# A change to a kernel

A Trainium2 kernel in raw Bass. Each change is traced through the code before it is run; then its result is given, and at the end why.

## The inputs

From the reference program:

~~~python
D_MODEL = 1024
BATCH = 1
SEQ = 512
DEPTH = 1
DEC_BATCH = 1
DEC_SEQ = 32
PAST_LEN = 256
CHUNK = 64
D_CONV = D_MODEL // 2
CONV_A_W = 3
D_SSD = D_MODEL // 2
SSD_HEAD_DIM = 64
SSD_HEADS = D_SSD // SSD_HEAD_DIM
SSD_GROUPS = 2
SSD_HPG = SSD_HEADS // SSD_GROUPS
SSD_STATE = 128
SSD_CONV_W = 4
XBC_DIM = D_SSD + 2 * SSD_GROUPS * SSD_STATE
IN_SIZES = (D_CONV, D_CONV, D_CONV, D_SSD, XBC_DIM, SSD_HEADS)
IN_DIM = sum(IN_SIZES)
D_MIX = D_CONV + D_SSD
N_MEM = 256
MEM_HEADS = 4
MEM_HEAD_DIM = D_MODEL // MEM_HEADS
D_ATT = MEM_HEADS * MEM_HEAD_DIM
PEER_HEADS = 8
N_KEYS = 128
N_EXPERTS = N_KEYS * N_KEYS
PEER_TOPK = 16
PEER_DK = 256
PEER_DK_HALF = PEER_DK // 2
PEER_BLOCK = 128
EPS = 1e-6
kernel_name = "hybrid_stream_conv_ssd_peer_step"
~~~

The reference program's inputs, by name, type and shape:

~~~text
x_prompt: float32 [1, 512, 1024]
x_sample: float32 [1, 32, 1024]
mem_prompt: float32 [1, 256, 1024]
cache_conv_a: float32 [1, 1, 2, 512]
cache_conv_ssd: float32 [1, 1, 3, 1024]
state_ssd: float32 [1, 1, 8, 64, 128]
cache_mem_k: float32 [1, 1, 256, 4, 256]
cache_mem_v: float32 [1, 1, 256, 4, 256]
ln_mix_w: float32 [1, 1024]
w_in: float32 [1, 1024, 3080]
conv_a_w: float32 [1, 3, 512]
conv_s_w: float32 [1, 4, 1024]
conv_s_b: float32 [1, 1024]
dt_bias: float32 [1, 8]
a_log: float32 [1, 8]
d_skip: float32 [1, 8]
ssd_norm_w: float32 [1, 512]
w_out: float32 [1, 1024, 1024]
ln_mem_w: float32 [1, 1024]
mem_norm_w: float32 [1, 1024]
w_mq: float32 [1, 1024, 1024]
w_mk: float32 [1, 1024, 1024]
w_mv: float32 [1, 1024, 1024]
w_mo: float32 [1, 1024, 1024]
ln_ffn_w: float32 [1, 1024]
w_pq: float32 [1, 1024, 2048]
sub_keys: float32 [1, 8, 2, 128, 128]
u_tab: float32 [1, 16384, 1024]
v_tab: float32 [1, 16384, 1024]
final_norm_w: float32 [1024]
~~~

## The kernel

This version passes the check below. Parts that the changes do not touch are left out, as marked.

~~~python
from contextlib import ExitStack
import numpy as np
import concourse.bass as bass
from concourse import mybir
ALU = mybir.AluOpType
ACT = mybir.ActivationFunctionType
AXX = mybir.AxisListType.X
F32 = mybir.dt.float32
U32 = mybir.dt.uint32
P = 128
D = 1024
DC = D // P
SEQ, SAM = 512, 32
NT = 5
NP = SEQ // P
DCONV, DSSD, XBC = 512, 512, 1024
HS, HP, NS = 8, 64, 128
NMEM, MH, MD = 256, 4, 256
PH, NK, TOPK = 8, 128, 16
EPS = 1e-6
NEG = -3.0e38
NB = 6
BW = 256
# ... lines 24 to 29 stand in the diff
TG = [[0, 1], [2, 3, 4]]
NG = [2 * P, 2 * P + SAM]
QP4 = TOPK // 4
A_STEPS = 2 * PH
def rows(t):
    return P if t < NP else SAM
def group(t):
    return int(t >= 2)
def dense(g):
    s = []
    if g == 0:
        s += [("const",)]
    s += [("norm", 0, t) for t in TG[g]]
    if g == 0:
        s += [("memn", 0), ("memn", 1)]
    s += [("in", g, b, m) for b in ("gc", "v", "gb", "x0") for m in range(4)]
    s += [("keep", g, "u"), ("keep", g, "x0")]
    s += [("ca", g, 0), ("ca", g, 1), ("in", g, "x1", 0), ("ca", g, 2), ("in", g, "x1", 1), ("ca", g, 3), ("cs", g, 0),
          ("in", g, "x1", 2), ("cs", g, 1), ("in", g, "x1", 3), ("dt", g), ("keep", g, "x1"), ("cs", g, 2)]
    z = [("z", g, q, t) for q in range(2) for t in TG[g]]
    for c in range(3, 8):
        s += z[:1] + [("cs", g, c)]
        z = z[1:]
    s += z
    kv = [("kv", kv, q, mt) for kv in range(2) for q in range(4) for mt in range(2)] if g == 0 else [("oc",)]
    for t in TG[g]:
        for part in ("s1", "s2", "s3", "s4"):
            s += [(part, t)] + kv[:2]
            kv = kv[2:]
        if t >= NP - 1:
            s += [("ho", t - NP + 1)]
# ... lines 61 to 79 left out
def mix():
    gather = [x for i in range(A_STEPS) for x in [("g", i, k) for k in range(4)] + [("r", i)]]
    gather.insert(gather.index(("g", PH, 3)) + 1, ("leave", 0))
    gather.insert(gather.index(("r", PH + 1)) + 1, ("final", 0))
    slots = [x for x in gather if x[0] == "g" and x[1] < A_STEPS - 2]
# ... lines 85 to 121 left out
        return [(("yt", seg[1]), "D")]
    if k == "a1":
        return [(("s", seg[1], hp), "A") for hp in range(2)]
    if k == "a2":
        return [(("pt", seg[1], q), "A") for q in range(2)] + [(("ot", seg[1], q), "A") for q in range(2)]
    return []
JOBS = [j for seg in DENSE0 + MIX for j in jobs_of(seg)]
SEQN = {k: n for n, (k, _) in enumerate(JOBS)}
OWNER = dict(JOBS)
ORD = {}
for _own in "AD":
    for _i, _k in enumerate(k for k, o in JOBS if o == _own):
        ORD[_k] = _i
ROOTS = [s for s in DENSE0 + MIX if s[0] in ("norm", "memn", "s4", "leave")] + [("leave", t) for t in range(1, NT)]
SCALED = [s for s in ROOTS if s[0] != "leave"]
BLOCKS = []
for _g in range(2):
    _l = TG[_g][-1]
    BLOCKS += [("w_in", c + BW * h, ("in", _g, b, 2 * h + 1))
               for b, c in (("gc", 512), ("v", 1024), ("gb", 0), ("x0", 2048), ("x1", 2560)) for h in range(2)]
    BLOCKS += [("w_in", 1536 + BW * q, ("z", _g, q, _l)) for q in range(2)]
    if _g == 0:
        BLOCKS += [(w, BW * q, ("kv", kv, q, 1)) for kv, w in enumerate(("w_mk", "w_mv")) for q in range(4)]
    BLOCKS += [("w_out", BW * q, ("o", _g, q, _l)) for q in range(4)]
# ... lines 146 to 151 stand in the diff
    ctx = ExitStack()
    with ctx:
        def sb(name, shape, dt=F32):
            return ctx.enter_context(nc.sbuf_tensor(name, shape, dt))
        def sem(name):
            return ctx.enter_context(nc.semaphore(name))
        X = sb("X", [P, NT, D])
        XN = sb("XN", [P, NT, D])
        ident = sb("ident", [P, P])
        tri = sb("tri", [P, P])
        stk = sb("stk", [P, P])
        EPSC = sb("EPSC", [P, 1])
        iota_i = sb("iota_i", [P, TOPK], mybir.dt.int32)
        iota = sb("iota", [P, TOPK])
        SMR = sb("SMR", [SM_ROWS, P])
        SMT = sb("SMT", [P, SM_ROWS])
        G_FFN = sb("G_FFN", [P, D])
        G_FIN = sb("G_FIN", [P, D])
        VB = sb("VB", [P, 3 * HS])
        IDX = sb("IDX", [P, NT * P], U32)
        OC = sb("OC", [P, 64])
        OCT = sb("OCT", [64, P])
        HU = sb("HU", [P, 4, 2])
        HX = sb("HX", [P, 8, 3])
# ... lines 176 to 185 left out
        BIG = sb("BIG", [P, 3 * DC * BW + 4096 + 2 * RA * D])
        PT_ = sb("PEER", [P, 2700])
        AR = sb("AR", [P, 15816])
        PSB = ctx.enter_context(nc.psum_tensor("PSB", [P, 8, 512], F32))
# ... lines 190 to 198 left out
        SCA = cut(BIG, 6144, 2, 2 * PH * NK)
        ring_a = cut(BIG, 10240, 2 * RA, D)
        UA, VA = ring_a[:, 0:RA], ring_a[:, RA:2 * RA]
        UB, VB_ = cut(BIG, 0, RB, D), ring_a
# ... lines 203 to 235 left out
        SCB = cut(AR, 8960, 3, 2 * PH * NK)
# ... lines 237 to 246 left out
        DG = take_(RD, P)
# ... lines 248 to 255 left out
        LGS = take_(PH, TOPK)
        LGF = LGS.rearrange("p h k -> p (h k)")
        GS = take_(2, PH)
        GE, GSUM, GR = take_(2, TOPK), take_(2), take_(2)
        HID, GH, WT = take_(2, TOPK), take_(2, TOPK), take_(2, TOPK)
        IU, IV = take_(2, TOPK, u=True), take_(2, TOPK, u=True)
        assert g_[0] <= 2700, g_[0]
        x_in = [sem(f"x_in{t}") for t in range(NT)]
        small_in, vec_in, mem_in, state_in, wdt_in = map(sem, "small_in vec_in mem_in state_in wdt_in".split())
        kv_in, sk_in, gain_in = map(sem, "kv_in sk_in gain_in".split())
        w_in = [sem(f"w_in{i}") for i in range(NW)]
        const_step, const_ok = sem("const_step"), sem("const_ok")
        pe_done = sem("pe_done")
        ev = {"A": sem("act_drained"), "D": sem("dve_drained")}
        act_step, dve_step = sem("act_step"), sem("dve_step")
        root_done = sem("root_done")
        xs_done = sem("xs_done")
        conv_done, silu_done, kept = sem("conv_done"), sem("silu_done"), sem("kept")
        oc_done, outs = sem("oc_done"), sem("outs")
        sp_nx, sp_e, sp_u, sp_l, ea_done, dta_done = map(sem, "sp_nx sp_e sp_u sp_l ea_done dta_done".split())
        da_done, dec_done, ex_done, le_done, m_done, xdt_done, xdd_done, h_done, y_done = map(
            sem, "da_done dec_done ex_done le_done m_done xdt_done xdd_done h_done y_done".split())
        ya_done, mx_done, p_done = map(sem, "ya_done mx_done p_done".split())
        topk_step, topk_done, topk_s_done, lg_done, exp_done, gr_done = map(
            sem, "topk_step topk_done topk_s_done lg_done exp_done gr_done".split())
        lgs_done, exps_done, gates_step, gates_done, sc_clear = map(
            sem, "lgs_done exps_done gates_step gates_done sc_clear".split())
# ... lines 283 to 290 stand in the diff
            s0 = (t - TG[group(t)][0]) * P
            return slice(s0 + (gap if t == NP else 0), s0 + (gap if t == NP else 0) + rows(t))
        def segs(g, hist):
            first = (slice(0, 256), slice(hist, hist + 256))
            if g == 0:
                return [first]
            s0 = 256 + {0: 2, 2: 4, 3: 6}[hist]
            return [first, (slice(256, 256 + SAM), slice(s0, s0 + SAM))]
        def wait_job(eng, key):
            eng.wait_ge(pe_done, SEQN[key] + 1)
        def wait_drained(eng, key):
            eng.wait_ge(ev[OWNER[key]], ORD[key] + 1)
        def bank_of(key):
            return PSB[:, 2 + SEQN[key] % NB, :]
        def bc(ap, shape):
            return ap.broadcast_to(shape)
        def u_row(i, s):
# ... lines 308 to 313 stand in the diff
            else:
                eng.wait_ge(inb[s % RB], (i - A_STEPS) * (16 * TOPK // RB) + 16 * (s // RB + 1))
        def load_block(sp, i):
            name, col, _ = BLOCKS[i]
            sp.dma_start(WB[:, i % NW], a[name][0, :, col:col + BW].rearrange("(c p) n -> p c n", p=P)).then_inc(w_in[i % NW], 16)
        block = ctx.enter_context(nc.Block())
        @block.sync
        def _(sp):
            xp = a["x_prompt"].rearrange("b (t p) d -> (b t) p d", p=P)
            sp.dma_start(X[:, 0, :], xp[0]).then_inc(x_in[0], 16)
            load_block(sp, 0)
            for name, r, pat in (("ln_mix_w", SM_MIX, "l (c p) -> (l c) p"), ("mem_norm_w", SM_MEMN, "l (c p) -> (l c) p"),
                                 ("ln_mem_w", SM_LMEM, "l (c p) -> (l c) p"), ("ssd_norm_w", SM_SSD, "l (c p) -> (l c) p"),
                                 ("conv_a_w", SM_CA, "l k (c p) -> (l k c) p"), ("conv_s_w", SM_CS, "l k (c p) -> (l k c) p"),
                                 ("conv_s_b", SM_CB, "l (c p) -> (l c) p"), ("cache_conv_a", SM_HA, "l b k (c p) -> (l b k c) p"),
                                 ("cache_conv_ssd", SM_HS, "l b k (c p) -> (l b k c) p")):
                src = a[name].rearrange(pat, p=P)
                sp.dma_start(SMR[r:r + src.shape[0], :], src).then_inc(small_in, 16)
            sp.dma_start(S0[:, :, :], a["state_ssd"].rearrange("l b (x h) p n -> (h p) (l b x) n", h=2)).then_inc(state_in, 16)
            sp.dma_start(X[:, 1, :], xp[1]).then_inc(x_in[1], 16)
            load_block(sp, 1)
            load_block(sp, 2)
            sp.dma_start(MEM, a["mem_prompt"].rearrange("b (t p) d -> p (b t) d", p=P)).then_inc(mem_in, 16)
            sp.dma_start(WDT[:, :, :], a["w_in"][0, :, 3072:3080].rearrange("(c p) n -> p c n", p=P)).then_inc(wdt_in, 16)
            for i, name in enumerate(("dt_bias", "a_log", "d_skip")):
                sp.dma_start(VB[:, i * HS:(i + 1) * HS], a[name].broadcast_to([P, HS])).then_inc(vec_in, 16)
            for i in range(NW, len(BLOCKS)):
                name, col, key = BLOCKS[i]
                if i == BLOCK_AT[("w_in", 1536, 0)]:
                    for t in range(2, NP):
                        sp.dma_start(X[:, t, :], xp[t]).then_inc(x_in[t], 16)
                    sp.dma_start(X[0:SAM, NP, :], a["x_sample"].rearrange("b p d -> (b p) d")).then_inc(x_in[NP], 16)
# ... lines 346 to 352 left out
                if i == BLOCK_AT[("w_mq", 2 * BW, 1)]:
# ... lines 354 to 360 left out
                    wait_job(sp, ("o", 1, 3, NP))
# ... lines 362 to 372 left out
            sp.wait_ge(xs_done, SCALED.index(("norm", 2, NP)) + 1)
            for q in range(1, 4):
                sp.dma_start(XN[q * SAM:(q + 1) * SAM, NP, :], XN[0:SAM, NP, :]).then_inc(relaid_x, 16)
            yp = o["y_prompt"].rearrange("b (t p) d -> (b t) p d", p=P)
            def leave(t):
                sp.wait_ge(y_norm, t + 1)
                dst = yp[t] if t < NP else o["y_sample"].rearrange("b p d -> (b p) d")
# ... lines 380 to 382 left out
            sp.wait_ge(topk_s_done, PH)
            for q in range(1, 4):
                sp.dma_start(IDX[q * SAM:(q + 1) * SAM, NP * P:NP * P + 32],
                             IDX[0:SAM, NP * P + 32 * q:NP * P + 32 * q + 32]).then_inc(relaid_i, 16)
# ... lines 387 to 394 left out
        def _(pool):
# ... lines 396 to 400 left out
            link(pool.memset(ident[:, :], 0.0))
            link(pool.affine_select(out=ident[:, :], in_=ident[:, :], compare_op=ALU.not_equal, fill=1.0, base=0,
# ... lines 403 to 413 left out
            link(pool.iota(iota_i[:, :], pattern=[[1, TOPK]], base=0, channel_multiplier=0))
            link(pool.tensor_copy(iota[:, :], iota_i[:, :]))
            link(pool.memset(HU[:, :, :], 0.0))
            link(pool.memset(HX[:, :, :], 0.0))
            link(pool.memset(E3[:, :], 0.0))
            pool.memset(DTV[:, :, :], 0.0).then_inc(const_ok, 1)
            utab = a["u_tab"].rearrange("l e d -> (l e) d")
            vtab = a["v_tab"].rearrange("l e d -> (l e) d")
            def fetch(dst, table, idx, arrived):
                pool.indirect_dma_start(out=dst, out_offset=None, in_=table,
                                        in_offset=bass.IndirectOffsetOnAxis(ap=idx, axis=0)).then_inc(arrived, 16)
            def take(buf, i, before):
                pool.sem_inc(pool_passed, 1)
                pool.tensor_copy(buf, IDX[:, bass.ds(i * TOPK, TOPK)]).then_inc(idx_copied, 1)
                pool.wait_ge(idx_copied, before + 1)
                pool.sem_inc(pool_passed, 1)
            def first_group(i):
                return isinstance(i, int) and i < A_STEPS
            def fetch_u(i, par, s):
                r = RA if first_group(i) else RB
                if not (isinstance(i, int) and (i == 0 or i == A_STEPS) and s < r):
                    pool.wait_ge(u_used, i * TOPK + (s - r + 1))
                    pool.sem_inc(pool_passed, 1)
                fetch(u_row(i, s), utab, IU[:, par, s:s + 1], (ua_in if first_group(i) else ub_in)[s % r])
# ... lines 438 to 447 stand in the diff
                if with_u:
                    if isinstance(i, int) and i >= NP * PH - 1:
                        pool.wait_ge(relaid_i, 48)
                    else:
                        pool.wait_ge(topk_done, i + 2)
                    take(IU[:, 1 - par, :], i + 1, 1 + 2 * i)
                take(IV[:, par, :], i, (2 + 2 * i) if with_u else (1 + 2 * i))
                for s in range(TOPK):
                    if with_u:
                        fetch_u(i + 1, 1 - par, s)
                    fetch_v(i, par, s)
            pool.wait_ge(outs, 16 * 2)
            pool.wait_ge(topk_done, 1)
            take(IU[:, 0, :], 0, 0)
            for s in range(TOPK):
                fetch_u(0, 0, s)
            for i in range(0, A_STEPS + 2):
                step(i, i % 2)
            with pool.Fori(A_STEPS // 2 + 1, NP * PH // 2 - 1) as j:
                step(2 * j, 0)
                step(2 * j + 1, 1)
            for i in range(NP * PH - 2, STEPS):
                step(i, i % 2, with_u=i + 1 < STEPS)
        @block.tensor
        def _(pe):
# ... lines 473 to 483 left out
            def transposes(key, parts, n=P):
                b = open_job(key)
                for c, src in enumerate(parts):
                    k = src.shape[0]
                    last = pe.transpose(b[0:n, c * P:c * P + k], src, ident[0:k, 0:k])
# ... lines 489 to 542 left out
            def s1(t):
# ... lines 544 to 549 left out
                for c in range(4):
                    last = pe.transpose(b[0:n, c * P:(c + 1) * P], XB[:, c, cs], ident[:, :])
                done(last)
                b = open_job(("tb", t))
                for k in range(2):
                    last = pe.transpose(b[0:n, k * P:(k + 1) * P], XB[:, 4 + k, cs], ident[:, :])
# ... lines 556 to 570 left out
            def s3(t):
                n, st, cs = rows(t), int(t == NP), loc(t, 3)
# ... lines 573 to 575 left out
                elif t == 0:
# ... lines 577 to 599 left out
            def ho(k):
                wait_drained(pe, ("st", NP - 1 + k))
# ... lines 602 to 612 left out
            def a1(t):
                g, n, st = group(t), rows(t), int(t == NP)
# ... lines 615 to 626 left out
            def a2(t):
                g, n, st = group(t), rows(t), int(t == NP)
# ... lines 629 to 638 left out
                        h = (4 * q + c) // 2
                        for mc in range(2):
                            last = pe.matmul(b[:, c * P:c * P + n], v[:, mc, (4 * q + c) * P:(4 * q + c + 1) * P],
                                             PT[:, 2 * h + mc, 0:n], start=(mc == 0), stop=(mc == 1))
                    done(last)
            def mo(g, q, t):
                if q == 0:
                    wait_drained(pe, ("ot", t, 1))
                token_major(("mo", g, q, t), use_block("w_mo", BW * q, g), rows(t), lambda c: QTg[g][:, c, loc(t)])
            def sk(g, q):
                pe.wait_ge(sk_in, 16 * (g + 1))
                transposes(("sk", g, q), [SK[:, 4 * q + j, :] for j in range(4)])
            def pq(g, m):
                if m == 0:
                    wait_drained(pe, ("xt", 2, TG[g][-1], 1))
                feature_major(("pq", g, m), use_block("w_pq", BW * (m // 2), g), m % 2, XTg[g], NG[g])
            def sc(t, b4):
                g, n = group(t), rows(t)
                if b4 == 0:
                    wait_drained(pe, ("pq", g, 15))
                    wait_drained(pe, ("sk", g, 3))
                b = open_job(("sc", t, b4))
                for j in range(4):
# ... lines 662 to 687 stand in the diff
            for seg in DENSE0 + MIX:
# ... lines 689 to 694 stand in the diff
                    combine(2 * j)
                    combine(2 * j + 1)
            open_tile(NP)
            combine(STEPS - 2)
            combine(STEPS - 1, close=True)
        @block.scalar
        def _(act):
            def begin(key):
                wait_job(act, key)
                return bank_of(key)
            def drained(ins):
                ins.then_inc(ev["A"], 1)
            nstep = [0]
            def link(ins):
                nstep[0] += 1
                ins.then_inc(act_step, 1)
                act.wait_ge(act_step, nstep[0])
            def root_mean_square(key, junk, x, n, width):
                col = ROOTS.index(key)
                link(act.activation(junk, x, ACT.Square, scale=width ** -0.5, accum_out=SS[0:n, col:col + 1]))
                act.activation(SS[0:n, col:col + 1], SS[0:n, col:col + 1], ACT.Sqrt, bias=EPSC[0:n, :]).then_inc(root_done, 1)
            def norm(ph, t):
                n, g = rows(t), group(t)
                if ph == 0:
# ... lines 719 to 721 left out
                root_mean_square(("norm", ph, t), XN[0:n, t, :], X[0:n, t, :], n, D)
# ... lines 723 to 765 left out
            def s2(t):
                n = rows(t)
                wait_drained(act, ("ac", t))
                for k in range(2):
                    b = begin(("ab", t, k)).rearrange("p (h l) -> p h l", h=4)
                    act.copy(E3[:, HS + 4 * k:HS + 4 * k + 4], b[:, :, n - 1])
                    for h in range(4):
                        hh = 4 * k + h
                        last = act.activation(LE[0:n, hh, 0:n], b[0:n, h, 0:n], ACT.Relu, bias=E3[0:n, hh:hh + 1], scale=-1.0)
                    drained(last)
                act.wait_ge(ev["A"], ORD[("ab", t, 1)] + 1)
                act.activation(LE[0:n, :, 0:n], LE[0:n, :, 0:n], ACT.Exp, scale=-1.0).then_inc(le_done, 1)
# ... lines 778 to 795 left out
            def a1(t):
# ... lines 797 to 799 left out
                for hp in range(2):
                    act.wait_ge(mx_done, 2 * t + hp + 1)
                    b = begin(("s", t, hp))
                    for h in range(2):
                        hh = 2 * hp + h
                        last = act.activation(PR[0:n, hh, :], b[0:n, h * NMEM:(h + 1) * NMEM], ACT.Exp,
                                              bias=MX[0:n, o4 + hh:o4 + hh + 1], scale=MD ** -0.5,
# ... lines 807 to 812 left out
                    drained(act.copy(PT[:, 4 * q:4 * q + 4, 0:n], b[:, :, 0:n]))
                for q in range(2):
                    b = begin(("ot", t, q)).rearrange("p (c m) -> p c m", c=4)
                    drained(act.copy(QTg[g][:, 4 * q:4 * q + 4, loc(t)], b[:, :, 0:n]))
            def sk(g, q):
                b = begin(("sk", g, q))
                drained(act.copy(SKT[:, 4 * q:4 * q + 4, :], b.rearrange("p (c m) -> p c m", c=4)))
            def pq(g, m):
                drained(act.copy(QPg[g][:, m, :], begin(("pq", g, m))[:, 0:NG[g]]))
            def sc(t, b4):
                if OWNER[("sc", t, b4)] == "D":
                    return
                if t == NP and b4 == 0:
                    act.wait_ge(sc_clear, 1)
                dst = SCA[:, t] if t < 2 else SCB[:, t - 2]
                b = begin(("sc", t, b4))
                drained(act.copy(dst[0:rows(t), b4 * 512:(b4 + 1) * 512], b[0:rows(t), :]))
            def gate_exp(i, par):
                act.wait_ge(lg_done, i + 1)
                act.activation(GE[:, par, :], GE[:, par, :], ACT.Exp, accum_out=GSUM[:, par:par + 1]).then_inc(exp_done, 1)
            def gelu(i, par):
                act.wait_ge(u_used, i * TOPK + TOPK)
                act.activation(GH[:, par, :], HID[:, par, :], ACT.Gelu).then_inc(gelu_done, 1)
            def diags(i, par, mat, s0=0, s1_=TOPK):
# ... lines 837 to 848 stand in the diff
                act.wait_ge(tile_out, t + 1)
                root_mean_square(("leave", t), XN[0:n, t, :], X[0:n, t, :], n, D)
            def quarter(i, k):
                if i == 0 and k == 0:
                    gate_exp(0, 0)
                    gate_exp(1, 1)
                if i >= 1:
                    diags(i - 1, (i - 1) % 2, ident[:, :], QP4 * k, QP4 * (k + 1))
            def rest(i):
                gelu(i, i % 2)
                gate_exp(i + 2, i % 2)
            act.wait_ge(const_ok, 1)
            does = {"norm": norm, "memn": memn, "in": in_, "dt": dt, "cs": cs, "z": z, "kv": kv, "s1": s1, "s2": s2, "s4": s4,
                    "ho": ho, "kt": kt, "q": q_, "a1": a1, "a2": a2, "sk": sk, "pq": pq, "sc": sc,
                    "g": quarter, "r": rest, "leave": leave}
            for seg in DENSE0 + MIX:
                if seg[0] in does:
                    does[seg[0]](*seg[1:])
            diags(A_STEPS - 1, 1, ident[:, :])
            leave(1)
            for t in range(2, NP):
                with act.Fori(t * PH // 2, (t + 1) * PH // 2 - (t == NP - 1)) as j:
                    for par in range(2):
                        gelu(2 * j + par, par)
                        gate_exp(2 * j + par + 2, par)
                        diags(2 * j + par, par, ident[:, :])
                if t < NP - 1:
                    leave(t)
            i = NP * PH - 2
            gelu(i, 0)
            diags(i, 0, ident[:, :])
            act.wait_ge(lgs_done, PH)
            act.activation(LGS, LGS, ACT.Exp).then_inc(exps_done, 1)
            gelu(i + 1, 1)
            diags(i + 1, 1, ident[:, :])
            leave(NP - 1)
            for par in range(2):
                gelu(i + 2 + par, par)
                diags(i + 2 + par, par, stk[:, :])
            leave(NP)
        @block.vector
        def _(dve):
# ... lines 891 to 905 left out
            def scaled_drain(key, dst, col, n):
                b = begin(key).rearrange("p (c m) -> p c m", c=4)[:, :, 0:n]
                drained(dve.tensor_tensor(dst, b, bc(SMT[:, col:col + 4].unsqueeze(2), [P, 4, n]), ALU.mult))
# ... lines 909 to 915 left out
            def norm(ph, t):
                n, g = rows(t), group(t)
                rs = inv_rms(("norm", ph, t), n)
                if ph == 2:
                    dve.wait_ge(gain_in, 32)
                    dve.scalar_tensor_tensor(out=XN[0:n, t, :], in0=X[0:n, t, :], scalar=rs, in1=G_FFN[0:n, :],
                                             op0=ALU.mult, op1=ALU.mult).then_inc(xs_done, 1)
                    return
                dve.tensor_scalar(XN[0:n, t, :], X[0:n, t, :], rs, None, ALU.mult).then_inc(xs_done, 1)
                for q in range(2):
                    scaled_drain(("xt", ph, t, q), XTg[g][:, 4 * q:4 * q + 4, loc(t)], (SM_MIX, SM_LMEM)[ph] + 4 * q, n)
            def memn(t):
                rs = inv_rms(("memn", t), P)
                dve.tensor_scalar(MEM[:, t, :], MEM[:, t, :], rs, None, ALU.mult).then_inc(xs_done, 1)
                for q in range(2):
                    scaled_drain(("mt", t, q), MT[:, 4 * q:4 * q + 4, t * P:(t + 1) * P], SM_MEMN + 4 * q, P)
            def in_(g, b, m):
# ... lines 933 to 945 left out
                if b == "v":
                    wait_drained(dve, ("in", g, "gc", m))
                    ps = begin(("in", g, b, m))
                    for s_, d_ in segs(g, 2):
                        last = dve.tensor_tensor(U[:, m, d_], ps[:, s_], U[:, m, d_], ALU.mult)
# ... lines 951 to 959 left out
            def keep(g, b):
                wait_block(g, {"u": "v"}.get(b, b))
                nk, c0, nc_, src, hist = (2, 0, 4, U, HU) if b == "u" else (3, {"x0": 0, "x1": 4}[b], 4, XB, HX)
                s1_ = slice(c0, c0 + nc_)
                if g == 0:
                    dve.tensor_copy(hist[:, s1_, :], src[:, s1_, 256:256 + nk]).then_inc(kept, 1)
                    return
                width = 4 if b == "u" else 8
                for j, first in ((0 if b == "u" else 16, 256), (8 if b == "u" else 40, 256 + SAM + nk)):
                    dst = OC[:, j:j + nk * width].rearrange("p (k c) -> p c k", k=nk)[:, s1_, :]
                    last = dve.tensor_copy(dst, src[:, s1_, first:first + nk])
# ... lines 971 to 974 left out
            def ca(g, c):
# ... lines 976 to 980 left out
                link(dve.tensor_scalar(acc, U[:, c, 0:ln], w(0), None, ALU.mult))
                for k in (1, 2):
                    link(dve.scalar_tensor_tensor(out=acc, in0=U[:, c, k:k + ln], scalar=w(k), in1=acc, op0=ALU.mult, op1=ALU.add))
                dve.tensor_tensor(GB[:, c, 0:ln], GB[:, c, 0:ln], acc, ALU.mult).then_inc(ya_done, 1)
                dve.wait_ge(ya_done, 4 * g + c + 1)
            def cs(g, c):
# ... lines 987 to 996 left out
                link(dve.tensor_scalar(acc, XB[:, c, 0:ln], w(0), None, ALU.mult))
                for k in (1, 2):
                    link(dve.scalar_tensor_tensor(out=acc, in0=XB[:, c, k:k + ln], scalar=w(k), in1=acc, op0=ALU.mult, op1=ALU.add))
                dve.scalar_tensor_tensor(out=acc, in0=XB[:, c, 3:3 + ln], scalar=w(3), in1=acc, op0=ALU.mult, op1=ALU.add).then_inc(conv_done, 1)
            def dt(g):
# ... lines 1002 to 1006 left out
                if g == 1:
                    dve.tensor_tensor(DTV[0:SAM, 0, 2 * HS:3 * HS], b[0:SAM, 2 * HS:3 * HS], VB[0:SAM, 0:HS], ALU.add)
                drained(dve.tensor_tensor(DTV[:, 0, 0:2 * HS].rearrange("p (t h) -> p t h", h=HS),
                                          b[:, 0:2 * HS].rearrange("p (t h) -> p t h", h=HS),
                                          bc(VB[:, 0:HS].unsqueeze(1), [P, 2, HS]), ALU.add))
                dve.wait_ge(ev["D"], ORD[("dt", g)] + 1)
                dve.scalar_tensor_tensor(out=r(1), in0=r(0), scalar=-1.0, in1=r(0), op0=ALU.mult, op1=ALU.min).then_inc(sp_nx, 1)
                dve.wait_ge(sp_e, g + 1)
                dve.tensor_scalar(r(3), r(2), 1.0, None, ALU.add).then_inc(sp_u, 1)
                dve.wait_ge(sp_u, g + 1)
                link(dve.tensor_scalar(r(5), r(3), -1.0, None, ALU.add))
                link(dve.scalar_tensor_tensor(out=r(7), in0=r(5), scalar=0.0, in1=r(2), op0=ALU.is_equal, op1=ALU.mult))
                dve.wait_ge(sp_l, g + 1)
                link(dve.scalar_tensor_tensor(out=r(4), in0=r(5), scalar=0.0, in1=r(4), op0=ALU.not_equal, op1=ALU.mult))
                link(dve.tensor_scalar(r(5), r(5), 2.0 ** -24, None, ALU.max))
                link(dve.reciprocal(r(5), r(5)))
                link(dve.tensor_tensor(r(4), r(4), r(2), ALU.mult))
                link(dve.tensor_tensor(r(4), r(4), r(5), ALU.mult))
                link(dve.tensor_tensor(r(4), r(4), r(7), ALU.add))
                link(dve.scalar_tensor_tensor(out=r(6), in0=r(0), scalar=0.0, in1=r(4), op0=ALU.max, op1=ALU.add))
                dve.wait_ge(ea_done, 1)
                v3 = lambda k: r(k).rearrange("p (t h) -> p t h", h=HS)
                dve.scalar_tensor_tensor(out=v3(7), in0=v3(6), scalar=-1.0, in1=bc(EA[:, :].unsqueeze(1), [P, nt, HS]),
                                         op0=ALU.mult, op1=ALU.mult).then_inc(dta_done, 1)
# ... lines 1031 to 1037 left out
            def s1(t):
# ... lines 1039 to 1044 left out
                drained(dve.tensor_tensor(CBM[0:n, :, 0:n], b[0:n, 0:2, 0:n], bc(tri[0:n, 0:n].unsqueeze(1), [n, 2, n]), ALU.mult))
                wait_drained(dve, ("tx", t))
                dve.tensor_tensor(XDT[0:n], XTK[0:n], bc(DTV[0:n, 6, lt * HS:(lt + 1) * HS].unsqueeze(2), [n, HS, HP]),
                                  ALU.mult).then_inc(xdt_done, 1)
            def s2(t):
# ... lines 1050 to 1054 left out
                for k in range(2):
                    last = dve.tensor_tensor(LE[0:n, 4 * k:4 * k + 4, 0:n], LE[0:n, 4 * k:4 * k + 4, 0:n],
                                             bc(CBM[0:n, k:k + 1, 0:n], [n, 4, n]), ALU.mult)
# ... lines 1058 to 1060 left out
                dve.tensor_tensor(XDD[0:n], XDT[0:n], bc(EX[0:n, 2 * HS:].unsqueeze(2), [n, HS, HP]), ALU.mult).then_inc(xdd_done, 1)
            def s3(t):
                n, g, st = rows(t), group(t), int(t == NP)
                lt = t - TG[g][0]
                b = begin(("yo", t)).rearrange("p (h q) -> p h q", h=HS)
                dve.tensor_tensor(T1[0:n], b[0:n], bc(EX[0:n, 0:HS].unsqueeze(2), [n, HS, HP]), ALU.mult).then_inc(ev["D"], 1)
                hst = HST[:, st, :].rearrange("p (h q) -> p h q", h=HS)
                link(dve.tensor_tensor(hst, hst, bc(EX[:, HS:2 * HS].unsqueeze(2), [P, HS, HP]), ALU.mult))
                b = begin(("yd", t)).rearrange("p (h q) -> p h q", h=HS)
                dve.tensor_tensor(T1[0:n], T1[0:n], b[0:n], ALU.add).then_inc(ev["D"], 1)
                if t:
                    wait_job(dve, ("yt", t - 1))
                link(dve.tensor_tensor(Y[0:n], XTK[0:n], bc(VB[0:n, 2 * HS:].unsqueeze(2), [n, HS, HP]), ALU.mult))
                b = begin(("st", t))
                dve.tensor_tensor(HST[:, st, :], HST[:, st, :], b, ALU.add).then_inc(ev["D"], 1)
                link(dve.tensor_tensor(Y[0:n], Y[0:n], T1[0:n], ALU.add))
                dve.tensor_tensor(Y[0:n], Y[0:n], ZS[0:n, lt, :].rearrange("p (h q) -> p h q", h=HS), ALU.mult).then_inc(y_done, 1)
            def s4(t):
# ... lines 1079 to 1081 left out
                dve.tensor_scalar(Y[0:n], Y[0:n], rs, None, ALU.mult).then_inc(xs_done, 1)
                scaled_drain(("yt", t), YBT[:, :, loc(t)], SM_SSD, n)
            def residual(kind):
                def add(g, q, t):
                    n = rows(t)
                    b = begin((kind, g, q, t))
                    xs = X[0:n, t, q * BW:(q + 1) * BW]
                    drained(dve.tensor_tensor(xs, b[0:n, 0:BW], xs, ALU.add))
                return add
            def a1(t):
                n, o4 = rows(t), (t % 2) * MH
                for hp in range(2):
# ... lines 1094 to 1096 left out
                    dve.tensor_scalar(mx, mx, -MD ** -0.5, None, ALU.mult).then_inc(mx_done, 1)
# ... lines 1098 to 1100 left out
                dve.tensor_tensor(PR[0:n], PR[0:n], bc(rc.unsqueeze(2), [n, MH, NMEM]), ALU.mult).then_inc(p_done, 1)
            def sc(t, b4):
                if t == NP and b4 == 0:
# ... lines 1104 to 1109 left out
            def routing(call, src, idx_at, finished):
# ... lines 1111 to 1115 left out
                def sync(plain=False):
                    dve.wait_ge(topk_step, base + k[0])
                    if not plain and not isinstance(base, int):
                        dve.sem_inc(dve_passed, 1)
# ... lines 1120 to 1128 left out
                def keys2():
# ... lines 1130 to 1135 left out
                    also(dve.tensor_tensor(CO, bc(TV[:, 0, :].unsqueeze(2), [P, TOPK, TOPK]), bc(TV[:, 1:2, :], [P, TOPK, TOPK]), ALU.add))
# ... lines 1137 to 1149 left out
                def experts():
# ... lines 1151 to 1154 left out
                                               bc(iota[:, :].unsqueeze(1), [P, TOPK, TOPK]), ALU.is_equal))
                    sync(plain=True)
                    for h in range(2):
                        also(dve.tensor_tensor(e3[h], e3[h], bc(TI[:, h:h + 1, :], [P, TOPK, TOPK]), ALU.mult))
                    sync(plain=True)
                    also(dve.tensor_reduce(EQS, EQ.rearrange("p h (k j) -> p h k j", j=TOPK), AXX, ALU.add))
                    sync(plain=True)
                    dve.scalar_tensor_tensor(out=IDX[:, bass.ds(idx_at, TOPK)], in0=EQS[:, 0, :], scalar=float(NK),
                                             in1=EQS[:, 1, :], op0=ALU.mult, op1=ALU.add).then_inc(finished, 1)
                    assert k[0] == TOPK_LINKS, k[0]
                return [keys, keys2, pairs, experts]
            def scores(i):
                if isinstance(i, int) and i < A_STEPS:
                    return SCA.rearrange("p t k -> p (t k)")[:, i * 256:(i + 1) * 256]
                return SCB.rearrange("p t k -> p (t k)")[:, bass.ds((i - A_STEPS) * 256, 256)]
            def route(i, call):
                return routing(call, scores(i), i * TOPK, topk_done)
            def logits(i, par):
                if not (isinstance(i, int) and i < 2):
                    dve.wait_ge(w_done, i - 1)
                dve.tensor_scalar(GE[:, par, :], CV, CV[:, 0:1], None, ALU.subtract).then_inc(lg_done, 1)
            def dots(i, par, x, s0=0, s1_=TOPK):
                for s in range(s0, s1_):
                    landed(dve, ua_in, ub_in, i, s)
# ... lines 1179 to 1190 stand in the diff
                dve.scalar_tensor_tensor(out=XN[0:n, t, :], in0=X[0:n, t, :], scalar=rs, in1=G_FIN[0:n, :],
                                         op0=ALU.mult, op1=ALU.mult).then_inc(y_norm, 1)
            pieces = {}
            def quarter(i, k):
                if i == 0 and k == 0:
                    for first in range(2):
                        for f in route(first, first):
                            f()
                        dve.wait_ge(topk_done, first + 1)
                        logits(first, first)
                dots(i, i % 2, XN[:, i // PH, :], QP4 * k, QP4 * (k + 1))
                if k == 0:
                    if i + 2 == A_STEPS:
                        for own in "AD":
                            last_sc = [("sc", t, b) for t in TG[1] for b in range(4) if OWNER[("sc", t, b)] == own]
                            if last_sc:
                                wait_drained(dve, last_sc[-1])
                    if i == 0:
                        for b4 in range(4):
# ... lines 1210 to 1215 stand in the diff
                logits(i + 2, i % 2)
            def ready_scores():
                for b4 in range(4):
                    wait_drained(dve, ("sc", 0, b4))
            does = {"const": const, "norm": norm, "memn": memn, "in": in_, "keep": keep, "ca": ca, "cs": cs, "dt": dt, "oc": oc,
                    "kt": kt, "s1": s1, "s2": s2, "s3": s3, "s4": s4, "o": residual("o"), "a1": a1, "mo": residual("mo"),
                    "sc": sc, "g": quarter, "r": rest, "final": final}
            for seg in DENSE0:
                if seg[0] in does:
                    does[seg[0]](*seg[1:])
            ready_scores()
# ... lines 1227 to 1232 stand in the diff
                                 SCB.rearrange("p t k -> p (t k)")[:, bass.ds((p - A_STEPS // 2) * 256 + 2 * 2048, 256)],
                                 (p - A_STEPS // 2) * TOPK + NP * P, topk_s_done):
                    f()
                dve.tensor_scalar(LGF[:, bass.ds((p - A_STEPS // 2) * TOPK, TOPK)], CV, CV[:, 0:1], None, ALU.subtract).then_inc(lgs_done, 1)
            def pair(j, t):
                for par in range(2):
                    i = 2 * j + par
                    dots(i, par, XN[:, t, :])
                    for f in route(i + 2, first_call + 3 * (j - A_STEPS // 2) + 2 * par):
                        f()
                    gated(i, par)
                    logits(i + 2, par)
                    if par == 0:
                        sample_route(j)
            with dve.Fori(A_STEPS // 2, A_STEPS // 2 + PH // 2) as j:
                pair(j, 2)
            final(1)
            with dve.Fori(A_STEPS // 2 + PH // 2, A_STEPS - 1) as j:
                pair(j, 3)
            final(2)
            i = NP * PH - 2
            dots(i, 0, XN[:, 3, :])
            sample_last = A_STEPS - 1
            for f in routing(first_call + 3 * (sample_last - A_STEPS // 2), SCB.rearrange("p t k -> p (t k)")[:, 2 * 2048 + 7 * 256:3 * 2048],
                             7 * TOPK + NP * P, topk_s_done):
# ... lines 1258 to 1263 left out
            dve.tensor_reduce(GS[:, 0, :], LGS, AXX, ALU.add).then_inc(gates_step, 1)
# ... lines 1265 to 1267 left out
            dve.tensor_tensor(LGS, LGS, bc(GS[:, 1, :].unsqueeze(2), [P, PH, TOPK]), ALU.mult).then_inc(gates_done, 1)
            dve.wait_ge(relaid_x, 48)
            for par in range(2):
                dots(i + 2 + par, par, XN[:, NP, :])
                dve.wait_ge(relaid_g, 48)
                dve.wait_ge(gates_done, 1)
                dve.wait_ge(gelu_done, i + 3 + par)
                dve.tensor_tensor(WT[:, par, :], LGF[:, par * TOPK:(par + 1) * TOPK], GH[:, par, :], ALU.mult).then_inc(w_done, 1)
# ... lines 1276 to 1300 left out
~~~

## The check

Each version is built for the chip and then run in the instruction-level simulator with its race detector on. The run must end, and the outputs must be finite and agree with the reference within bounds. A version can fail by a data race, a semaphore race, a deadlock, NaN or inf, wrong values, a read of memory that it has not written, or a refusal by the build. The simulator fills memory that was never written with NaN and refuses most reads of bytes that still belong to an earlier tile.

## Change 1, to the kernel above

~~~diff
--- before.py
+++ after.py
@@ -24,6 +24,7 @@
 NW = 3
 RA, RB = 4, 8
 RD = 4
+VE = 1
 STEPS = NP * PH + 2
 SM_MIX, SM_MEMN, SM_LMEM, SM_SSD, SM_CA, SM_CS, SM_CB, SM_HA, SM_HS = 0, 8, 16, 24, 28, 40, 72, 80, 88
 SM_ROWS = 112
@@ -146,6 +147,14 @@
     BLOCKS += [("w_mq", BW * q, ("q", _g, 2 * q + 1)) for q in range(4)]
     BLOCKS += [("w_mo", BW * q, ("mo", _g, q, _l)) for q in range(4)]
     BLOCKS += [("w_pq", BW * q, ("pq", _g, 2 * q + 1)) for q in range(8)]
+def pe_row(i, s):
+    if isinstance(i, int) and i < A_STEPS:
+        return i * (TOPK - QP4 * VE) + s // RA * (RA - VE) + s % RA
+    return i * TOPK + (s - A_STEPS * QP4 * VE)
+def dve_row(i, s):
+    return i * QP4 * VE + s // RA * VE + s % RA - (RA - VE)
+def on_dve(i, s):
+    return isinstance(i, int) and i < A_STEPS and s % RA >= RA - VE
 BLOCK_AT = {b: i for i, b in enumerate((w, c, k[1] if k[0] != "kv" else 0) for w, c, k in BLOCKS)}
 TOPK_LINKS = 24
 def build_program(nc, a, o):
@@ -283,8 +292,8 @@
         idx_copied, relaid_x, relaid_i, relaid_g = map(sem, "idx_copied relaid_x relaid_i relaid_g".split())
         ua_in, va_in = [sem(f"ua_in{r}") for r in range(RA)], [sem(f"va_in{r}") for r in range(RA)]
         ub_in, vb_in = [sem(f"ub_in{r}") for r in range(RB)], [sem(f"vb_in{r}") for r in range(RB)]
-        u_used, v_used, gelu_done, w_done, diag_done, tile_out = map(
-            sem, "u_used v_used gelu_done w_done diag_done tile_out".split())
+        u_used, v_used, v_added, gelu_done, w_done, diag_done, tile_closed, tile_out = map(
+            sem, "u_used v_used v_added gelu_done w_done diag_done tile_closed tile_out".split())
         y_norm, y_out = sem("y_norm"), sem("y_out")
         dve_passed, pool_passed = sem("dve_passed"), sem("pool_passed")
         def loc(t, gap=0):
@@ -308,6 +317,8 @@
             return UA[:, s % RA, :] if isinstance(i, int) and i < A_STEPS else UB[:, s % RB, :]
         def v_row(i, s):
             return VA[:, s % RA, :] if isinstance(i, int) and i < A_STEPS else VB_[:, s % RB, :]
+        def dg_at(i, s):
+            return pe_row(i, s) % RD if isinstance(i, int) else s % RD
         def landed(eng, ina, inb, i, s):
             if isinstance(i, int) and i < A_STEPS:
                 eng.wait_ge(ina[s % RA], 16 * (i * (TOPK // RA) + s // RA + 1))
@@ -438,10 +449,19 @@
             def fetch_v(i, par, s):
                 r = RA if first_group(i) else RB
                 if isinstance(i, int) and i == A_STEPS and s < RB:
-                    pool.wait_ge(u_used if s < RA else v_used, A_STEPS * TOPK)
+                    if s < RA:
+                        pool.wait_ge(u_used, A_STEPS * TOPK)
+                    elif s < RB - VE:
+                        pool.wait_ge(v_used, pe_row(A_STEPS, 0))
+                    else:
+                        pool.wait_ge(v_added, A_STEPS * QP4 * VE)
                     pool.sem_inc(pool_passed, 1)
+                elif on_dve(i, s):
+                    if dve_row(i, s) >= VE:
+                        pool.wait_ge(v_added, dve_row(i, s) - VE + 1)
+                        pool.sem_inc(pool_passed, 1)
                 elif not (isinstance(i, int) and i == 0 and s < r):
-                    pool.wait_ge(v_used, i * TOPK + (s - r + 1))
+                    pool.wait_ge(v_used, pe_row(i, s) + 1 - (r if r == RB else RA - VE))
                     pool.sem_inc(pool_passed, 1)
                 fetch(v_row(i, s), vtab, IV[:, par, s:s + 1], (va_in if first_group(i) else vb_in)[s % r])
             def step(i, par, with_u=True):
@@ -662,26 +682,35 @@
                     last = pe.matmul(b[0:n, j * P:(j + 1) * P], QPg[g][:, 4 * b4 + j, loc(t)], SKT[:, 4 * b4 + j, :],
                                      start=True, stop=True)
                 done(last)
-            def open_tile(t):
-                if t:
-                    pe.wait_ge(tile_out, t)
+            def residual_rows(t, **kw):
                 n = rows(t)
                 for hf in range(2):
-                    pe.matmul(PSB[:, hf, :], ident[0:n, :], X[0:n, t, hf * 512:(hf + 1) * 512], start=True, stop=False,
-                              skip_group_check=True)
+                    last = pe.matmul(PSB[:, hf, :], ident[0:n, :], X[0:n, t, hf * 512:(hf + 1) * 512], skip_group_check=True, **kw)
+                return last
+            def open_tile(t):
+                pe.wait_ge(tile_out, t)
+                residual_rows(t, start=True, stop=False)
+            def close_tile(t):
+                pe.wait_ge(v_added, (t + 1) * PH * QP4 * VE)
+                residual_rows(t, start=False, stop=True).then_inc(tile_closed, 1)
             def combine(i, s0=0, s1_=TOPK, close=False):
                 for s in range(s0, s1_):
+                    if on_dve(i, s):
+                        continue
                     landed(pe, va_in, vb_in, i, s)
-                    pe.wait_ge(diag_done, i * TOPK + (s + 1))
+                    pe.wait_ge(diag_done, pe_row(i, s) + 1)
+                    opens = isinstance(i, int) and i < A_STEPS and i % PH == 0 and s == 0
+                    if opens and i:
+                        pe.wait_ge(tile_out, i // PH)
                     for hf in range(2):
-                        last = pe.matmul(PSB[:, hf, :], DG[:, s % RD, :], v_row(i, s)[:, hf * 512:(hf + 1) * 512],
-                                         start=False, stop=close and s == TOPK - 1, skip_group_check=True)
+                        last = pe.matmul(PSB[:, hf, :], DG[:, dg_at(i, s), :], v_row(i, s)[:, hf * 512:(hf + 1) * 512],
+                                         start=opens, stop=close and s == TOPK - 1, skip_group_check=True)
                     last.then_inc(v_used, 1)
             def quarter(i, k):
                 if i >= 1:
-                    if (i - 1) % PH == 0 and k == 0:
-                        open_tile((i - 1) // PH)
                     combine(i - 1, QP4 * k, QP4 * (k + 1))
+                    if i == PH and k == 3:
+                        close_tile(0)
             does = {"const": const, "norm": norm, "memn": memn, "in": in_, "dt": dt, "z": z, "oc": oc, "kv": kv, "kt": kt,
                     "s1": s1, "s2": s2, "s3": s3, "s4": s4, "ho": ho, "o": o_, "q": q_, "a1": a1, "a2": a2, "mo": mo,
                     "sk": sk, "pq": pq, "sc": sc, "g": quarter}
@@ -689,6 +718,7 @@
                 if seg[0] in does:
                     does[seg[0]](*seg[1:])
             combine(A_STEPS - 1)
+            close_tile(1)
             for t in range(2, NP):
                 open_tile(t)
                 with pe.Fori(t * PH // 2, (t + 1) * PH // 2) as j:
@@ -837,12 +867,17 @@
                 if s0 == 0:
                     act.wait_ge(w_done, i + 1)
                 for s in range(s0, s1_):
-                    if not (isinstance(i, int) and i * TOPK + s < RD):
-                        act.wait_ge(v_used, i * TOPK + (s - RD + 1))
-                    act.activation(DG[:, s % RD, :], mat, ACT.Copy, scale=WT[:, par, s:s + 1]).then_inc(diag_done, 1)
+                    if on_dve(i, s):
+                        continue
+                    if not (isinstance(i, int) and pe_row(i, s) < RD):
+                        act.wait_ge(v_used, pe_row(i, s) + (1 - RD))
+                    act.activation(DG[:, dg_at(i, s), :], mat, ACT.Copy, scale=WT[:, par, s:s + 1]).then_inc(diag_done, 1)
             def leave(t):
                 n = rows(t)
-                act.wait_ge(v_used, min(t + 1, NP) * PH * TOPK if t < NP else STEPS * TOPK)
+                if t < 2:
+                    act.wait_ge(tile_closed, t + 1)
+                else:
+                    act.wait_ge(v_used, pe_row((t + 1) * PH if t < NP else STEPS, 0))
                 for hf in range(2):
                     last = act.copy(X[0:n, t, hf * 512:(hf + 1) * 512], PSB[0:n, hf, :])
                 last.then_inc(tile_out, 1)
@@ -1179,12 +1214,24 @@
                     u = u_row(i, s)
                     dve.tensor_tensor_reduce(u, u, x, 1.0, 0.0, ALU.mult, ALU.add, HID[:, par, s:s + 1]).then_inc(u_used, 1)
             def gated(i, par):
+                if isinstance(i, int) and 2 <= i < A_STEPS + 2:
+                    dve.wait_ge(v_added, (i - 1) * QP4 * VE)
                 dve.wait_ge(exp_done, i + 1)
                 dve.reciprocal(GR[:, par:par + 1], GSUM[:, par:par + 1]).then_inc(gr_done, 1)
                 dve.wait_ge(gr_done, i + 1)
                 dve.wait_ge(gelu_done, i + 1)
                 dve.scalar_tensor_tensor(out=WT[:, par, :], in0=GE[:, par, :], scalar=GR[:, par:par + 1], in1=GH[:, par, :],
                                          op0=ALU.mult, op1=ALU.mult).then_inc(w_done, 1)
+            def add_rows(i, s0=0, s1_=TOPK):
+                for s in range(s0, s1_):
+                    if on_dve(i, s):
+                        landed(dve, va_in, vb_in, i, s)
+                        dve.wait_ge(w_done, i + 1)
+                        if dve_row(i, s):
+                            dve.wait_ge(v_added, dve_row(i, s))
+                        x = X[:, i // PH, :]
+                        dve.scalar_tensor_tensor(out=x, in0=v_row(i, s), scalar=WT[:, i % 2, s:s + 1], in1=x, op0=ALU.mult,
+                                                 op1=ALU.add).then_inc(v_added, 1)
             def final(t):
                 n = rows(t)
                 rs = inv_rms(("leave", t), n)
@@ -1210,6 +1257,8 @@
                             wait_drained(dve, ("sc", 1, b4))
                     pieces[i] = route(i + 2, i + 2)
                 pieces[i][k]()
+                if i >= 1:
+                    add_rows(i - 1, QP4 * k, QP4 * (k + 1))
             def rest(i):
                 gated(i, i % 2)
                 dve.wait_ge(w_done, i + 1)
@@ -1227,6 +1276,7 @@
             for seg in MIX:
                 if seg[0] in does:
                     does[seg[0]](*seg[1:])
+            add_rows(A_STEPS - 1)
             first_call = A_STEPS + 2
             def sample_route(p):
                 for f in routing(first_call + 3 * (p - A_STEPS // 2) + 1,
~~~

### Trace

1. The diff, in order.
 - `VE = 1`, and the helpers `pe_row`, `dve_row` and `on_dve`, which split the V rows of steps 0..15.
 - New semaphores `v_added` and `tile_closed`.
 - `dg_at` picks the DG slot.
 - `fetch_v` on Pool gets new waits on `v_used` and `v_added`.
 - PE: `open_tile` is split into `residual_rows`, `open_tile` and `close_tile`. `combine` skips DVE rows and opens banks 0 and 1 itself. There are calls `close_tile(0)` and `close_tile(1)`.
 - ACT: `diags` skips DVE rows, and `leave` waits on `tile_closed` for t < 2.
 - DVE: `gated` waits on `v_added`. `add_rows` accumulates into X and is called in `quarter` and once after MIX.

2. Row numbers. For i < 16, PE takes 12 rows per step: `pe_row(0,0)=0`, `pe_row(0,14)=11`, `pe_row(1,0)=12`, `pe_row(15,14)=180+9+2=191`. The other branch gives `pe_row(16,0)=256-64=192`, so the two meet. `dve_row` runs 0..3 in step 0, and `dve_row(15,15)=63`, 64 rows in all. Both numberings are dense.

3. DG ring of four. For a register i, the slot is `s % RD`. The true row 16i+s-64 has the same remainder mod 4. ACT waits for `v_used >= pe_row-3` before writing a slot, which is completion of the row four earlier. `landed` still counts DMA arrivals per slot, and one fetch per s remains. Slots agree between writer and reader.

4. Do V slots get overwritten early? PE row (1,0) waits for `v_used >= 12+1-3 = 10`, so row 9, (0,12), has been read from slot 0. DVE row (1,3) has number 4 and waits for `v_added >= 4`, so (0,15) is done. At step 16, s=4..6 wait for `v_used >= 192` and s=7 waits for `v_added >= 64`; these are the VA slots in use by PE and DVE respectively. At s=8 the wait is 200+1-8=193, which is row (16,0). Reuse is covered.

5. PSUM accumulation. `opens` is true at (0,0) and (8,0), so the first matmul in each of banks 0 and 1 has `start=True`. The Trainium skill's PSUM page says a first matmul clears the bits and overwrites; later rows add. At i=8 the PE waits for `tile_out >= 1` first, so ACT has copied the banks out. Jobs use banks 2..7. The residual now enters last with `start=False` and adds once. Values hold: X holds residual plus DVE rows, and PSUM holds the PE rows.

6. Can X be read too early in `close_tile(0)`? It waits for `v_added >= 1*8*4 = 32`, and DVE row 31 is (7,15), added in quarter (8,3). ACT then waits for `tile_closed`, attached to the last matmul, and the TensorE page of the skill says matmuls complete in program order. Each DVE add also waits for the preceding `v_added` count. This access is ordered.

7. Does the steady schedule progress? Take Pool step 5. `fetch_u(6,4)` waits for `u_used >= 6*16+1 = 97`, dots (6,0). On DVE, quarter (6,0) comes after quarter (5,3), whose `add_rows(4,12,16)` needs V row (4,15), fetched in Pool step 4. Nothing there needs a later fetch. `fetch_v(5,7)` waits for `v_added >= 21`, row (5,3), added in quarter (6,0) after dots (6,0..3), whose U rows Pool has already issued. The chain moves, since each add is placed behind dots of the same quarter of the next step.

8. Tile 0 closing. PE blocks at quarter (8,3) until DVE has passed its own (8,3). The U rows of step 8 come from Pool step 7. `fetch_v(7,14)`, the last PE fetch there, needs `v_used >= 93`, which is row (7,10), combined in PE quarter (8,2). No cycle.

9. The tail is different: `add_rows(A_STEPS - 1)` runs in one piece after MIX, not interleaved with the dots of step 16. Is that consistent with Pool's order? MIX contains `("g", i, k)` only for i in `range(A_STEPS)`, so dots cover steps 0..15 and leave `u_used = 256`. Dots of step 16 come first in `pair(j, 2)` at j=8, program order after `add_rows(15)`.

10. Pool step 15 loops over s with `fetch_u(16, s)` followed by `fetch_v(15, s)`.
 - For s=0..7 `fetch_u` skips its wait, because `i == A_STEPS and s < r` with r=RB=8.
 - `fetch_v(15,3)` waits for `v_added >= 60`, given by quarter (15,3).
 - `fetch_v(15,7)` waits for `v_added >= 61`, given by the first tail add.
 - For s=8, `fetch_u(16,8)` waits for `u_used >= 16*16 + (8-8+1) = 257`. That count is the first dot of step 16.

11. DVE in the tail: s=3 lands and is added, count 61. s=7 lands and is added, count 62. s=11 calls `landed`, with target `16*(15*4 + 2 + 1) = 1008` on `va_in[3]`. The fetch giving that is `fetch_v(15,11)`, which stands behind `fetch_u(16,8)` in Pool's program. Pool waits for `u_used` 257; DVE, the engine that raises it in `dots`, waits for V row (15,11). Each waits for the other.

12. Could another line break it? `u_used` is raised in the printed `dots` instruction, once per row, and the tail `add_rows` has no dots between its rows. Before the change, V rows of step 15 were consumed by PE alone, so DVE was free to enter `pair(8, 2)` and release Pool. The cycle is new and does not depend on timing.

13. Other engines follow: PE stalls in `combine(15)` at s=8, whose V row is also unfetched, and ACT in `diags(15)` for lack of `v_used`. The new `gated` wait at i=15, `v_added >= 56`, is met earlier: row 55 is (13,15), added in quarter (14,3).

14. Weighing. The numbering, slot reuse, PSUM start and X ordering all close. The tail cycle between Pool's `fetch_u(16,8)` and DVE's `add_rows(15)` at s=11 is certain on every schedule, and no earlier fault was found. The forecast is a hang.

Verdict before the run: it deadlocks (chance of passing: 3 in 100).

### Result

The version deadlocked.

~~~text
DeadlockException: Deadlock detected!
simulate(): machine quiescent with 13 timeline(s) still parked — deadlock:
  Core 0: PL waits for DVE, DVE waits for PL.
  The program has branches, so an instruction said to be still to come may never run.
  Core 0: PL is stuck at I-2986 (EventSemaphore, just before kernel.py:434): u_used (Sem187) is 256 and must be >= 257. DVE I-13777 (ISA, kernel.py:1215) would add 1, but comes 8 instructions after I-12381, where DVE is stuck; 127 more instructions would add to it.
  Core 0: DVE is stuck at I-12381 (EventSemaphore, just before kernel.py:1233): va_in3 (Sem170) is 992 and must be >= 1008. PL I-3024 (DMACopy, kernel.py:434) would add 16, but comes 23 instructions after I-2986, where PL is stuck; 1 more instruction would add to it.
  Core 0: ACT is stuck at I-9459 (Activation, kernel.py:874): v_used (
~~~

## Trying a fix

Steps 10 to 12 found it: Pool at `u_used` 256 of 257 is `fetch_u(16, 8)`, DVE at `va_in3` 992 of 1008 is row (15,11). The ACT line is cut. Fetching step 15's V rows before step 16's U rows breaks the cycle outside the register loop.

~~~diff
--- before.py
+++ after.py
@@ -473,8 +473,13 @@
                     take(IU[:, 1 - par, :], i + 1, 1 + 2 * i)
                 take(IV[:, par, :], i, (2 + 2 * i) if with_u else (1 + 2 * i))
+                v_first = isinstance(i, int) and i == A_STEPS - 1
+                if v_first:
+                    for s in range(TOPK):
+                        fetch_v(i, par, s)
                 for s in range(TOPK):
                     if with_u:
                         fetch_u(i + 1, 1 - par, s)
-                    fetch_v(i, par, s)
+                    if not v_first:
+                        fetch_v(i, par, s)
             pool.wait_ge(outs, 16 * 2)
             pool.wait_ge(topk_done, 1)
~~~

Step 15's V fetches wait only for `v_used` and `v_added`, raised by the tails of PE and DVE without any U row of step 16. `add_rows(15)` then ends at 64 and `dots` can raise `u_used` to 257. All counts stay the same, and the first UB fetches only move later, behind the same `topk_done` wait. The risk left is a race in the register loop that the deadlock hid; `gated(17)` rewrites WT, but ACT orders it through `tile_closed`. Chance of passing: 85 in 100.

The patched version passed the check.

The run confirms that nothing in step 15's V fetches needs a U row of step 16, and it showed no race in the register loop; the patched version was not run on a chip. Not all of those fetches wait for the tails, as the try has it: the first four wait for `v_used` 178 to 180 and `v_added` 60, which PE and DVE raise in quarter (15,3), again without a U row of step 16. The patch cures the cycle and keeps all 64 DVE rows. It gives up an overlap: the first eight U rows of step 16 are no longer fetched among step 15's V rows. The other printed `add_rows` calls follow `dots` of the next step, so none needs the same mend.

## Why change 1 failed

The deciding rule is that a queue and an engine which wait in program order deadlock when each one's increment stands behind the other's wait. It comes from the code and the message. Before the change DVE consumed no V row, so it reached the dots of step 16 whatever V rows of step 15 Pool had still to fetch for PE. These are real semaphore waits, so a chip would hang as well (not run).

The trace in hindsight. The forecast was right, and by the right cause; steps 10 and 11 decided it. The message also shows ACT at `v_used`, as step 13 expects, but is cut before the count: by the code PE stops after 180+6 = 186 rows, and the DG slot of row 190 would need 187. That the run reached step 15 bears out step 8's finding of no cycle at tile 0. The patched version passed with the accumulation and X order of steps 5 and 6 unchanged, which supports them in the simulator, not on a chip.

To carry over. When a second engine starts consuming rows that one queue fetches interleaved with another stream, check the hand-over step: a batch placed before that engine's next use of the other stream can need a fetch queued behind that very use.
